# Modulated transformer block with differential and neighbourhood attention and gated feed-forward

A Trainium2 kernel in Tile, and a series of changes to it. Each change is traced through the code, then its result is given.

The kernel normalises and modulates x, then computes four differential-attention heads (`Da`) and four pairs of neighbourhood-attention heads (`Na`), eight query tiles each, followed by the output projection, a gated feed-forward network and a final norm. The operands of the large matmuls are split into a high and a low F32R part, and TensorE sums their products, mostly three per term, in PSUM. In the unit loop each step issues the next unit's `score`, the previous unit's `pv` and the current unit's `trans`, while `fill` interleaves queued generators that project the coming heads. Tiles share slots by tag (`big` 3, `small` 2, `qk` 2, `t8` 8, `w` 4), and the semaphores follow from the recorded data and slot dependencies. `InOrder` can add an edge from each matmul or transpose to the one before it in code; in this version `pin` is False throughout.

## The inputs

The reference program's inputs, by name, type and shape:

~~~text
x: float32 [1, 1024, 1024]
c: float32 [1, 1024]
w_ada: float32 [1, 1024, 6144]
b_ada: float32 [1, 6144]
g_mix: float32 [1, 1024]
w_in: float32 [1, 1024, 3072]
rpb: float32 [1, 8, 15, 31]
lambda_q1: float32 [1, 64]
lambda_k1: float32 [1, 64]
lambda_q2: float32 [1, 64]
lambda_k2: float32 [1, 64]
subln_w: float32 [1, 128]
w_out: float32 [1, 1024, 1024]
g_ffn: float32 [1, 1024]
w_gate_up: float32 [1, 1024, 5632]
w_down: float32 [1, 2816, 1024]
g_final: float32 [1024]
~~~

## The kernel

This version passes the check below.

~~~python
from contextlib import ExitStack
import ml_dtypes
import numpy as np
import concourse.bass as bass
import concourse.tile as tile
from concourse import mybir
from concourse._compat import with_exitstack
F32 = mybir.dt.float32
F32R = mybir.dt.float32r
BF16 = mybir.dt.bfloat16
F16 = mybir.dt.float16
AF = mybir.ActivationFunctionType
ALU = mybir.AluOpType
PSUM = bass.MemoryType.PSUM
DRAM = bass.MemoryType.DRAM
P = 128
D = 1024
S = 1024
NT = 8
KT = 8
DFF = 2816
NF = DFF // P
FG = 4
WB = 4
PIN = False
EPS = 1e-6
BIG = 1e30
FMAX = 3.4028234663852886e38
DOWN = 2.0 ** -40
LAMBDA_INIT = 0.8 - 0.6 * 1.0
SLOPES = [0.25, 0.0625, 0.015625, 0.00390625]
N_PAR = 65
def shape_constants():
    p = np.arange(P)
    pc, pr = p // 16, p % 16
    u, rk = np.arange(120), np.arange(16)
    dist = np.abs(64 * (pr[:, None, None] - rk[None, None, :]) + (pc[:, None, None] - (u[None, :, None] - 56)))
    dist = (SLOPES[0] * dist).reshape(P, 1920).astype(np.float16)
    def mask(i, j0, n):
        cq = 8 * i + pc
        ck = 8 * j0 + np.arange(n * 8)
        c0 = np.clip(cq - 8, 0, 48)
        r0 = np.clip(pr - 4, 0, 8)
        inc = (ck[None, :] >= c0[:, None]) & (ck[None, :] < c0[:, None] + 16)
        inr = (rk[None, :] >= r0[:, None]) & (rk[None, :] < r0[:, None] + 8)
        ok = inc[:, :, None] & inr[:, None, :]
        return np.where(ok, 0.0, BIG).reshape(P, n * P).astype(np.float32)
    masks = np.concatenate([mask(2, 1, 3), mask(0, 0, 2), mask(7, 6, 2)], axis=1).astype(ml_dtypes.bfloat16)
    eye = np.eye(P, dtype=np.float32)
    ident = np.concatenate([eye, eye[::-1]], axis=1)
    return {"dist": dist, "masks": masks, "ident": ident}
class InOrder:
    def __init__(self, tc, engine):
        self.tc, self.engine, self.last, self.pin = tc, engine, None, False
    def _next(self, ins):
        if self.pin and self.last is not None:
            self.after(ins, self.last)
        self.last = ins
        return ins
    def after(self, ins, first):
        self.tc.add_manual_dep(ins.ins, first.ins.name,
                               mybir.DependencyInfo(mybir.DependencyClass.NoSync, mybir.DependencyReason.DATA),
                               reason="order")
    def matmul(self, *args, **kw):
        return self._next(self.engine.matmul(*args, **kw))
    def transpose(self, *args, **kw):
        return self._next(self.engine.transpose(*args, **kw))
@with_exitstack
def block_kernel(ctx: ExitStack, tc: tile.TileContext, t: dict):
    nc = tc.nc
    V, A, G, PE, SY = nc.vector, nc.scalar, nc.gpsimd, InOrder(tc, nc.tensor), nc.sync
    x_v = t["x"].rearrange("(r c) d -> c r d", c=64)
    o_v = t["out"].rearrange("(r c) d -> c r d", c=64)
    wada_v = t["w_ada"].rearrange("(p j) n -> p j n", j=KT)
    win_v = t["w_in"].rearrange("(k p) n -> p k n", p=P)
    wout_v = t["w_out"].rearrange("(k p) n -> p k n", p=P)
    wgu_v = t["w_gate_up"].rearrange("(k p) n -> p k n", p=P)
    wdn_v = t["w_down"].rearrange("(f p) n -> f p n", p=P)
    cp = ctx.enter_context(tc.tile_pool(name="cp", bufs=1))
    gp = ctx.enter_context(tc.tile_pool(name="gp", bufs=1))
    sm = ctx.enter_context(tc.tile_pool(name="sm", bufs=1))
    ps = ctx.enter_context(tc.tile_pool(name="ps", bufs=1, space=PSUM))
    dr = ctx.enter_context(tc.tile_pool(name="dr", bufs=1, space=DRAM))
    def big(name):
        return ps.tile([P, 1024], F32, tag="big", bufs=3, name=name)
    def small(name):
        return ps.tile([P, 512], F32, tag="small", bufs=2, name=name)
    def raw_t(name):
        return gp.tile([P, 1024], F32, tag="raw", bufs=2, name=name)
    mx = ExitStack()
    qp_ = mx.enter_context(tc.tile_pool(name="qkp", bufs=2))
    mp = mx.enter_context(tc.tile_pool(name="mp", bufs=1))
    tp = ExitStack()
    dp = tp.enter_context(tc.tile_pool(name="dp", bufs=1))
    x_in = []
    ident2 = cp.tile([P, 256], F32, name="ident2")
    for i in range(NT):
        tag, nb = ("p", 4) if i < 4 else ("pt", 6)
        x_in.append(mp.tile([P, D], F32, tag=tag, bufs=nb, name=f"x{i}"))
        SY.dma_start(out=x_in[i], in_=x_v[8 * i:8 * i + 8])
        if i == 0:
            SY.dma_start(out=ident2, in_=t["ident"])
    ident, anti = ident2[:, 0:128], ident2[:, 128:256]
    silc = cp.tile([P, KT], F32, name="silc")
    G.dma_start(out=silc, in_=t["c"].rearrange("(p j) -> p j", j=KT))
    par = mp.tile([N_PAR, P], F32, tag="sq", bufs=4, name="par")
    G.dma_start(out=par, in_=t["rows"])
    ones = cp.tile([P, P], F32, name="ones")
    G.memset(ones, 1.0)
    mean_e = cp.tile([P, 1], F32, name="mean_e")
    G.memset(mean_e, 1.0 / P)
    mhalf = cp.tile([P, 8], F32, name="mhalf")
    G.memset(mhalf, -0.5)
    A.activation(out=silc, in_=silc, func=AF.Silu)
    cols = cp.tile([P, N_PAR], F32, name="cols")
    pp = small("pp")
    PE.transpose(pp[:, 0:N_PAR], par, ident[0:N_PAR, 0:N_PAR])
    V.tensor_copy(out=cols, in_=pp[:, 0:N_PAR])
    cols1 = cp.tile([P, KT], F32, name="cols1")
    V.tensor_scalar(out=cols1, in0=cols[:, 24:32], scalar1=1.0, scalar2=None, op0=ALU.add)
    subw = cp.tile([P, 1], F32, name="subw")
    V.tensor_scalar(out=subw, in0=cols[:, 64:65], scalar1=1.0 - LAMBDA_INIT, scalar2=None, op0=ALU.mult)
    AB = cp.tile([P, 2, 2, KT], F32, name="AB")
    gcol = cp.tile([P, 2, KT], F32, name="gcol")
    def rstd_of(ssq, name):
        r = sm.tile([P, 2], F32, tag="rstd", bufs=6, name=name)
        G.tensor_scalar(out=r[:, 0:1], in0=ssq, scalar1=1.0 / D, scalar2=EPS, op0=ALU.mult, op1=ALU.add)
        G.tensor_tensor(out=r[:, 1:2], in0=r[:, 0:1], in1=mhalf[:, 0:1], op=ALU.pow)
        return r[:, 1:2]
    def split_w(raw, pool, name, **kw):
        kw = kw or {"tag": "w", "bufs": WB}
        hi = pool.tile([P, 1024], F32R, name=f"{name}_h", **kw)
        lo = pool.tile([P, 1024], F32R, name=f"{name}_l", **kw)
        A.activation(out=hi, in_=raw, func=AF.Copy)
        G.tensor_tensor(out=lo, in0=raw, in1=hi.bitcast(F32), op=ALU.subtract)
        return hi, lo
    def modcols(acc, c0, ncol, dst, b0, g0, name):
        pm = small(name)
        for n in range(ncol):
            PE.matmul(pm[:, n:n + 1], acc[:, n * P:(n + 1) * P], ones[:, 0:1], start=True, stop=True)
        dst = dst[:, c0:c0 + ncol]
        V.tensor_tensor(out=dst, in0=pm[:, 0:ncol], in1=cols[:, b0 + c0:b0 + c0 + ncol], op=ALU.add)
        if g0 is not None:
            V.scalar_tensor_tensor(out=dst, in0=dst, scalar=1.0, in1=cols[:, g0 + c0:g0 + c0 + ncol],
                                   op0=ALU.add, op1=ALU.mult)
    MOD_DST = {2: (gcol[:, 0, :], None), 3: (AB[:, 1, 1, :], None), 4: (AB[:, 1, 0, :], 8), 5: (gcol[:, 1, :], None)}
    def bcast_cols(dst, src, pool, tag, nb, name):
        for n in range(2):
            dg = pool.tile([P, 512], F32, tag=tag, bufs=nb, name=f"{name}d{n}")
            pm = small(f"{name}b{n}")
            for e in range(4):
                V.tensor_scalar(out=dg[:, e * P:(e + 1) * P], in0=ident, scalar1=src[:, 4 * n + e:4 * n + e + 1],
                                scalar2=None, op0=ALU.mult)
                PE.matmul(pm[:, e * P:(e + 1) * P], ones, dg[:, e * P:(e + 1) * P], start=True, stop=True)
            A.activation(out=dst[:, n * 512:(n + 1) * 512], in_=pm, func=AF.Copy)
    o_dram = [dr.tile([P, S], F32, name=f"o_dram{c}") for c in range(8)]
    lamv = mp.tile([P, 4, 64], F32, tag="sq", bufs=4, name="lamv")
    lsrc = t["lambdas"]
    G.dma_start(out=lamv, in_=bass.AP(tensor=lsrc.tensor, offset=lsrc.offset, ap=[[0, P], [64, 4], [1, 64]]))
    lprod = mp.tile([P, 64], F32, tag="sq", bufs=4, name="lprod")
    lam = cp.tile([P, 4], F32, name="lam")
    for n in range(2):
        V.tensor_tensor_reduce(out=lprod, in0=lamv[:, 2 * n, :], in1=lamv[:, 2 * n + 1, :], scale=1.0, scalar=0.0,
                               op0=ALU.mult, op1=ALU.add, accum_out=lam[:, n:n + 1])
    A.activation(out=lam[:, 0:2], in_=lam[:, 0:2], func=AF.Exp)
    V.tensor_tensor(out=lam[:, 2:3], in0=lam[:, 1:2], in1=lam[:, 0:1], op=ALU.subtract)
    V.tensor_scalar(out=lam[:, 3:4], in0=lam[:, 2:3], scalar1=-LAMBDA_INIT, scalar2=None, op0=ALU.add)
    neglam = lam[:, 3:4]
    xT = [qp_.tile([P, 4, KT, P], F32, tag="qk", name=f"xT{b}") for b in range(2)]
    for i in range(NT):
        xt = x_in[i]
        junk = mp.tile([P, D], BF16, tag="sq", bufs=4, name=f"junk{i}")
        ssq = sm.tile([P, 1], F32, tag="ssq", bufs=4, name=f"ssq{i}")
        A.activation(out=junk, in_=xt, func=AF.Square, accum_out=ssq)
        r = rstd_of(ssq, f"rs{i}")
        V.tensor_scalar(out=xt, in0=xt, scalar1=r, scalar2=None, op0=ALU.mult)
        pt = big(f"xtp{i}")
        for k in range(KT):
            PE.transpose(pt[:, k * P:(k + 1) * P], xt[:, k * P:(k + 1) * P], ident)
        dst = xT[i // 4][:, i % 4, :, :].rearrange("p a b -> p (a b)")
        if i % 2:
            V.tensor_copy(out=dst, in_=pt)
        else:
            A.activation(out=dst, in_=pt, func=AF.Copy)
    QB, KB, VB = 1536, 2048, 2560
    plan = [("c", QB), ("c", KB), ("c", QB + P), ("h", VB), ("h", VB), ("c", KB + P), ("h", VB + 256), ("h", VB + 256)]
    plan += [("c", QB + 2 * P), ("c", KB + 2 * P), ("c", QB + 3 * P), ("c", KB + 3 * P), ("h", 1024), ("h", 1024)]
    plan += [("c", 0), ("c", 512), ("c", P), ("c", 512 + P), ("h", 1280), ("h", 1280), ("c", 2 * P), ("c", 512 + 2 * P)]
    plan += [("c", 3 * P), ("c", 512 + 3 * P)]
    loaded = []
    def load_next(pool=None, **kw):
        n = len(loaded)
        if n >= len(plan):
            return
        kind, c0 = plan[n]
        raw = raw_t(f"w{n}_r")
        if kind == "c":
            SY.dma_start(out=raw.rearrange("p (k n) -> p k n", k=KT), in_=win_v[:, :, c0:c0 + P])
        else:
            kh = 1 if plan[n - 1] == plan[n] else 0
            SY.dma_start(out=raw.rearrange("p (k n) -> p k n", k=4), in_=win_v[:, 4 * kh:4 * kh + 4, c0:c0 + 256])
        loaded.append(split_w(raw, pool or gp, f"w{n}", **kw))
    used = [0]
    def next_w():
        while len(loaded) <= used[0]:
            load_next()
        used[0] += 1
        return loaded[used[0] - 1]
    wada_t = []
    for k in range(KT):
        if k < 2:
            load_next()
        elif k == 2:
            load_next(mp, tag="pt", bufs=6)
        tag, src_pool = ("v", mp) if k < 2 else ("t8", gp)
        wt = src_pool.tile([P, KT, 256], F32, tag=tag, bufs=2 if k < 2 else 8, name=f"wada{k}")
        SY.dma_start(out=wt[:, :, 0:128], in_=wada_v[:, :, k * P:(k + 1) * P])
        SY.dma_start(out=wt[:, :, 128:256], in_=wada_v[:, :, D + k * P:D + (k + 1) * P])
        wada_t.append(wt)
    start_w = [next_w() for _ in range(3)]
    hh = [gp.tile([P, 2, S], F32R, tag="t8", bufs=8, name=f"hh{k}") for k in range(4)]
    hl = [gp.tile([P, 2, S], F32R, tag="t8", bufs=8, name=f"hl{k}") for k in range(4)]
    sps = [big(f"sps{n}") for n in range(3)]
    NDVE = 6
    def start_mod(k):
        acc = mp.tile([P, 256], F32, tag="sq", bufs=4, name=f"acc{k}")
        V.tensor_scalar(out=acc, in0=wada_t[k][:, 0, :], scalar1=silc[:, 0:1], scalar2=None, op0=ALU.mult)
        for j in range(1, NDVE):
            V.scalar_tensor_tensor(out=acc, in0=wada_t[k][:, j, :], scalar=silc[:, j:j + 1], in1=acc,
                                   op0=ALU.mult, op1=ALU.add)
        pm = small(f"mp{k}")
        for n in range(2):
            for j in range(NDVE, KT):
                PE.matmul(pm[:, n:n + 1], wada_t[k][:, j, n * P:(n + 1) * P], silc[:, j:j + 1],
                          start=(j == NDVE), stop=False)
            PE.matmul(pm[:, n:n + 1], acc[:, n * P:(n + 1) * P], ones[:, 0:1], start=False, stop=True)
        a_c, b_c = AB[:, 0, 0, k:k + 1], AB[:, 0, 1, k:k + 1]
        V.scalar_tensor_tensor(out=a_c, in0=pm[:, 1:2], scalar=cols1[:, k:k + 1], in1=cols[:, k:k + 1],
                               op0=ALU.add, op1=ALU.mult)
        V.tensor_tensor(out=b_c, in0=pm[:, 0:1], in1=cols[:, 16 + k:17 + k], op=ALU.add)
        hi, lo = hh[k // 2][:, k % 2, :], hl[k // 2][:, k % 2, :]
        for b in range(2):
            xs = xT[b][:, :, k, :]
            hb = hi[:, b * 512:(b + 1) * 512].rearrange("p (a b) -> p a b", a=4)
            lb = lo[:, b * 512:(b + 1) * 512].rearrange("p (a b) -> p a b", a=4)
            A.activation(out=hb, in_=xs, func=AF.Identity, scale=a_c, bias=b_c)
            V.tensor_scalar(out=xs, in0=xs, scalar1=a_c, scalar2=b_c, op0=ALU.mult, op1=ALU.add)
            G.tensor_tensor(out=lb, in0=xs, in1=hb.bitcast(F32), op=ALU.subtract)
    def start_mm(k):
        hi, lo = hh[k // 2][:, k % 2, :], hl[k // 2][:, k % 2, :]
        for n in range(3):
            w_h, w_l = start_w[n]
            sl = slice(k * P, (k + 1) * P)
            for ti, (w, h) in enumerate([(w_h, hi), (w_l, hi), (w_h, lo)]):
                for hf in range(2):
                    PE.matmul(sps[n][:, hf * 512:(hf + 1) * 512], w[:, sl], h[:, hf * 512:(hf + 1) * 512],
                              start=(k == 0 and ti == 0), stop=(k == KT - 1 and ti == 2))
    start_mod(0)
    start_mod(1)
    for k in range(KT):
        start_mm(k)
        if k + 2 < KT:
            start_mod(k + 2)
    heads = {}
    def qk_t(key, slot):
        if key not in heads:
            heads[key] = qp_.tile([P, 5, S], F32R, tag="qk", name=f"qk{key}")
        return heads[key][:, slot, :]
    def evac_q(src, key):
        s0, s1 = qk_t(key, 0), qk_t(key, 1)
        A.activation(out=s0[0:64, :], in_=src[0:64, :], func=AF.Copy, scale=-0.125)
        A.activation(out=s1[64:128, :], in_=src[64:128, :], func=AF.Copy, scale=-0.125)
        V.scalar_tensor_tensor(out=s0[64:128, :], in0=src[0:64, :], scalar=-0.125, in1=s0[0:64, :].bitcast(F32),
                               op0=ALU.mult, op1=ALU.subtract)
        V.scalar_tensor_tensor(out=s1[0:64, :], in0=src[64:128, :], scalar=-0.125, in1=s1[64:128, :].bitcast(F32),
                               op0=ALU.mult, op1=ALU.subtract)
        return s0, s1
    def evac_k(src, key):
        k0, k1, kl = qk_t(key, 2), qk_t(key, 3), qk_t(key, 4)
        A.activation(out=k0[0:64, :], in_=src[0:64, :], func=AF.Copy)
        A.activation(out=k1[64:128, :], in_=src[64:128, :], func=AF.Copy)
        SY.dma_start(out=k0[64:128, :].bitcast(F32), in_=k0[0:64, :].bitcast(F32))
        SY.dma_start(out=k1[0:64, :].bitcast(F32), in_=k1[64:128, :].bitcast(F32))
        V.tensor_tensor(out=kl[0:64, :], in0=src[0:64, :], in1=k0[0:64, :].bitcast(F32), op=ALU.subtract)
        V.tensor_tensor(out=kl[64:128, :], in0=src[64:128, :], in1=k1[64:128, :].bitcast(F32), op=ALU.subtract)
        return k0, k1, kl
    qkv = {}
    def gen_qk(kind, key, name):
        w_h, w_l = next_w()
        load_next()
        hd = key[1] + (4 if key[0][0] == "n" else 0)
        slot = qk_t(hd, 0 if kind == "q" else 2)
        mark = G.memset(slot[:, 0:1].bitcast(F32), 0.0)
        out = big(name)
        for k in range(KT):
            sl = slice(k * P, (k + 1) * P)
            hi, lo = hh[k // 2][:, k % 2, :], hl[k // 2][:, k % 2, :]
            for ti, (w, h) in enumerate([(w_h, hi), (w_h, lo), (w_l, hi)]):
                for hf in range(2):
                    mm = PE.matmul(out[:, hf * 512:(hf + 1) * 512], w[:, sl], h[:, hf * 512:(hf + 1) * 512],
                                   start=(k == 0 and ti == 0), stop=(k == KT - 1 and ti == 2))
                    if k == 0 and ti == 0 and hf == 0:
                        PE.after(mm, mark)
            yield 1.28
        qkv[key] = evac_q(out, hd) if kind == "q" else evac_k(out, hd)
    def gen_v(n, evac):
        ws = [next_w(), next_w()]
        load_next()
        for half in range(2):
            out = big(f"v{n}p{half}")
            for ii in range(4):
                i = half * 4 + ii
                for k in range(KT):
                    w_h, w_l = ws[k // 4]
                    sl = slice((k % 4) * 256, (k % 4 + 1) * 256)
                    hi = hh[k // 2][:, k % 2, i * P:(i + 1) * P]
                    lo = hl[k // 2][:, k % 2, i * P:(i + 1) * P]
                    for ti, (h, w) in enumerate([(hi, w_h), (lo, w_h), (hi, w_l)]):
                        PE.matmul(out[:, ii * 256:(ii + 1) * 256], h, w[:, sl],
                                  start=(k == 0 and ti == 0), stop=(k == KT - 1 and ti == 2))
                    if k % 2:
                        yield 0.65
            evac(n, half, out)
        qkv["vd", n] = True
    def v_tiles(n):
        return [mp.tile([P, NT, 256], F32R, tag="v", bufs=2, name=f"v{n}_{z}") for z in range(2)]
    v_dram = {n: [dr.tile([P, NT * 256], F32, name=f"vd{n}_{z}") for z in range(2)] for n in (1, 2, 3)}
    def v_evac_here(n, half, src):
        if half == 0:
            qkv["v", n] = v_tiles(n)
        vh, vl = qkv["v", n]
        s = src.rearrange("p (a b) -> p a b", a=4)
        sl = slice(4 * half, 4 * half + 4)
        A.activation(out=vh[:, sl, :], in_=s, func=AF.Copy)
        V.tensor_tensor(out=vl[:, sl, :], in0=s, in1=vh[:, sl, :].bitcast(F32), op=ALU.subtract)
    def v_evac_away(n, half, src):
        for c in range(2):
            vh = mp.tile([P, 512], F32R, tag="sq", bufs=4, name=f"vsh{n}_{half}{c}")
            vl = mp.tile([P, 512], F32R, tag="sq", bufs=4, name=f"vsl{n}_{half}{c}")
            s = src[:, c * 512:(c + 1) * 512]
            A.activation(out=vh, in_=s, func=AF.Copy)
            V.tensor_tensor(out=vl, in0=s, in1=vh.bitcast(F32), op=ALU.subtract)
            c0 = half * 1024 + c * 512
            for z, vz in enumerate((vh, vl)):
                SY.dma_start(out=v_dram[n][z][:, c0:c0 + 512], in_=vz.bitcast(F32))
    def v_back(n):
        need(("vd", n))
        vt = v_tiles(n)
        for z in range(2):
            if n < 2:
                SY.dma_start(out=vt[z].rearrange("p a b -> p (a b)").bitcast(F32), in_=v_dram[n][z])
            else:
                for a in range(2):
                    dst = vt[a].rearrange("p j (m z b) -> p j m z b", m=2, z=2)[:, :, :, z, :].bitcast(F32)
                    src = v_dram[n][z].rearrange("p (j a m b) -> p j a m b", j=NT, a=2, m=2)[:, :, a, :, :]
                    for m in range(2):
                        SY.dma_start(out=dst[:, :, m, :], in_=src[:, :, m, :])
        qkv["v", n] = vt
    def tables(pr):
        tb = []
        for m in range(2):
            h = 2 * pr + m
            if "np" not in qkv:
                tp.close()
                qkv["np"] = np_ = mx.enter_context(tc.tile_pool(name="np", bufs=1, reuse_waits="tile"))
                qkv["masks"] = np_.tile([P, 896], BF16, name="masks")
                SY.dma_start(out=qkv["masks"], in_=t["masks"])
            npool, masks = qkv["np"], qkv["masks"]
            tbh = npool.tile([P, 896], F32, tag="tb", bufs=2, name=f"tb{h}")
            tz = tbh[:, 512:896]
            z = t["rpb"]
            SY.dma_start(out=tz, in_=bass.AP(tensor=z.tensor, offset=z.offset + 512 * h, ap=[[1, P], [1, 384]]))
            tpz = small(f"tpz{h}")
            PE.matmul(tpz[:, 0:384], anti, tz, start=True, stop=True)
            for d0, s0, n in ((0, 0, 384), (384, 128, 256), (640, 0, 256)):
                V.scalar_tensor_tensor(out=tbh[:, d0:d0 + n], in0=tpz[:, s0:s0 + n], scalar=-1.0,
                                       in1=masks[:, d0:d0 + n], op0=ALU.mult, op1=ALU.add)
            tb.append(tbh)
        qkv["tb", pr] = tb
    def gen_mod(which, n):
        dst, g0 = MOD_DST[which]
        acc = mp.tile([P, 512], F32, tag="acc", bufs=1, name=f"acc{which}{n}")
        c0 = which * D + 512 * n
        for j in range(KT):
            raw = mp.tile([P, 512], F32, tag="mraw", bufs=1, name=f"wm{which}{n}{j}")
            SY.dma_start(out=raw, in_=wada_v[:, j, c0:c0 + 512])
            A.activation(out=raw if j else acc, in_=raw, func=AF.Copy, scale=silc[:, j:j + 1])
            if j:
                G.tensor_tensor(out=acc, in0=raw, in1=acc, op=ALU.add)
            if j < KT - 1:
                yield
        modcols(acc, 4 * n, 4, dst, 16 + 8 * which, g0, f"mvp{which}{n}")
        yield
    queue = []
    def fill(us):
        while us > 0 and queue:
            try:
                us -= next(queue[0][1])
            except StopIteration:
                queue.pop(0)
    def need(key):
        while key not in qkv and queue:
            fill(0.01)
        assert key in qkv, key
    def add(key, gen):
        queue.append((key, gen))
    def scores(dst, m, qs, ks, kl, qsl, ksl):
        lo, hi = (0, 64) if m == 0 else (64, 128)
        PE.matmul(dst, qs[:, qsl], ks[:, ksl], start=True, stop=False)
        PE.matmul(dst, qs[lo:hi, qsl], kl[lo:hi, ksl], start=False, stop=True)
    def p_t(name):
        return mp.tile([P, S], F32, tag="p", bufs=4, name=name)
    def pt_t(name):
        return mp.tile([P, 4, 256], F32R, tag="pt", bufs=6, name=name)
    def o_stage(c):
        return mp.tile([P, 512], F32, tag="sq", bufs=4, name=f"o{c}")
    dist = dp.tile([P, 1920], F16, name="dist")
    SY.dma_start(out=dist, in_=t["dist"])
    class Da:
        def __init__(self, h, i):
            self.h, self.i = h, i
        def score(self):
            h, i = self.h, self.i
            if i == 0:
                need(("q", h)), need(("k", h))
                if h:
                    V.tensor_scalar(out=dist, in0=dist, scalar1=0.25, scalar2=None, op0=ALU.mult)
            q, k = qkv["q", h], qkv["k", h]
            self.st = sm.tile([P, 8], F32, tag="st", bufs=12, name=f"st{h}_{i}")
            self.p = []
            for m in range(2):
                s = big(f"s{h}_{i}_{m}")
                for n in range(2):
                    scores(s[:, n * 512:(n + 1) * 512], m, q[m], k[m], k[2],
                           slice(i * P, (i + 1) * P), slice(n * 512, (n + 1) * 512))
                pr = p_t(f"p{h}_{i}_{m}")
                d0 = (56 - 8 * i) * 16
                V.tensor_tensor_reduce(out=pr, in0=s, in1=dist[:, d0:d0 + 1024], scale=1.0, scalar=BIG,
                                       op0=ALU.add, op1=ALU.min, accum_out=self.st[:, m:m + 1])
                A.activation(out=pr, in_=pr, func=AF.Exp, scale=-1.0, bias=self.st[:, m:m + 1],
                             accum_out=self.st[:, 2 + m:3 + m])
                self.p.append(pr)
        def trans(self, ats):
            h, i, st, p = self.h, self.i, self.st, self.p
            e = i % 2
            if e == 0:
                ats[h, i // 2] = [[pt_t(f"at{z}{h}_{i // 2}_{b}") for b in range(2)] for z in "hl"]
            at_h, at_l = ats[h, i // 2]
            V.reciprocal(out=st[:, 4:5], in_=st[:, 3:4])
            V.scalar_tensor_tensor(out=st[:, 5:6], in0=st[:, 2:3], scalar=neglam, in1=st[:, 4:5],
                                   op0=ALU.mult, op1=ALU.mult)
            V.scalar_tensor_tensor(out=p[0], in0=p[1], scalar=st[:, 5:6], in1=p[0], op0=ALU.mult, op1=ALU.add)
            tps = big(f"at{h}_{i}")
            for j in range(KT):
                PE.transpose(tps[:, j * P:(j + 1) * P], p[0][:, j * P:(j + 1) * P], ident)
            for b in range(2):
                src = tps[:, b * 512:(b + 1) * 512].rearrange("p (a b) -> p a b", a=4)
                hi, lo = at_h[b][:, :, e * P:(e + 1) * P], at_l[b][:, :, e * P:(e + 1) * P]
                A.activation(out=hi, in_=src, func=AF.Copy)
                if b:
                    full = mp.tile([P, 4, P], F32, tag="sq", bufs=4, name=f"full{h}_{i}")
                    A.activation(out=full, in_=src, func=AF.Copy)
                    G.tensor_tensor(out=lo, in0=full, in1=hi.bitcast(F32), op=ALU.subtract)
                else:
                    V.tensor_tensor(out=lo, in0=src, in1=hi.bitcast(F32), op=ALU.subtract)
        def pv(self, ats, pvs):
            h, i = self.h, self.i
            if i % 2 == 0:
                return
            if h == 0:
                need(("vd", 0))
            vh, vl = qkv["v", h // 2]
            vsl = slice((h % 2) * P, (h % 2 + 1) * P)
            at_h, at_l = ats[h, i // 2]
            half, qp = i // 4, (i // 2) % 2
            if qp == 0:
                pvs[h, half] = small(f"pv{h}_{half}")
            dst = pvs[h, half][:, qp * 256:(qp + 1) * 256]
            for j in range(KT):
                for ti, (a, b) in enumerate([(vh, at_h), (vh, at_l), (vl, at_h)]):
                    PE.matmul(dst, a[:, j, vsl], b[j // 4][:, j % 4, :], start=(j == 0 and ti == 0),
                              stop=(j == KT - 1 and ti == 2))
            if qp == 1:
                self.sq = mp.tile([P, 512], F32, tag="sq", bufs=4, name=f"sq{h}_{half}")
                self.us = mp.tile([P, 512], F32, tag="sq", bufs=4, name=f"us{h}_{half}")
                A.activation(out=self.sq, in_=pvs[h, half], func=AF.Square, scale=DOWN)
                A.activation(out=self.us, in_=pvs[h, half], func=AF.Copy, scale=subw)
        def norm(self, units):
            h, i = self.h, self.i
            if i % 4 != 3:
                return
            half = i // 4
            ms = small(f"ms{h}_{half}")
            for e in range(4):
                PE.matmul(ms[:, e:e + 1], self.sq[:, e * P:(e + 1) * P], mean_e, start=True, stop=True)
            r = sm.tile([P, 20], F32, tag="rda", bufs=2, name=f"rda{h}_{half}")
            s2, cap, mse, rs = r[:, 0:4], r[:, 4:8], r[:, 8:12], r[:, 12:16]
            for e in range(4):
                st = units[h, half * 4 + e].st
                V.tensor_tensor(out=s2[:, e:e + 1], in0=st[:, 2:3], in1=st[:, 2:3], op=ALU.mult)
            V.tensor_scalar(out=cap, in0=s2, scalar1=FMAX * DOWN * DOWN / P, scalar2=None, op0=ALU.mult)
            V.scalar_tensor_tensor(out=mse, in0=s2, scalar=EPS * DOWN * DOWN, in1=ms[:, 0:4], op0=ALU.mult, op1=ALU.add)
            V.tensor_tensor(out=cap, in0=cap, in1=ms[:, 0:4], op=ALU.is_ge)
            G.tensor_tensor(out=rs, in0=mse, in1=mhalf[:, 0:4], op=ALU.pow)
            V.scalar_tensor_tensor(out=rs, in0=rs, scalar=DOWN, in1=cap, op0=ALU.mult, op1=ALU.mult)
            dg = mp.tile([P, 512], F32, tag="sq", bufs=4, name=f"dg{h}_{half}")
            for e in range(4):
                V.tensor_scalar(out=dg[:, e * P:(e + 1) * P], in0=ident, scalar1=rs[:, e:e + 1], scalar2=None,
                                op0=ALU.mult)
            self.dg = dg
        def finish(self):
            h, i = self.h, self.i
            if i % 4 != 3:
                return
            half = i // 4
            bc = small(f"bc{h}_{half}")
            for e in range(4):
                PE.matmul(bc[:, e * P:(e + 1) * P], ones, self.dg[:, e * P:(e + 1) * P], start=True, stop=True)
            o = o_stage(f"{h}_{half}")
            V.tensor_tensor(out=o, in0=self.us, in1=bc, op=ALU.mult)
            SY.dma_start(out=o_dram[4 + h][:, half * 512:(half + 1) * 512], in_=o)
    class Na:
        def __init__(self, pr, i):
            self.h, self.i = 4 + pr, i
            self.pr = pr
        def score(self):
            pr, i = self.pr, self.i
            if i == 0:
                need(("nq", pr)), need(("nk", pr)), tables(pr)
            q, k, tb = qkv["nq", pr], qkv["nk", pr], qkv["tb", pr]
            j0, j1 = max(i - 1, 0), min(i + 1, 7)
            self.nk, self.j0 = (j1 - j0 + 1) * P, j0
            nk = self.nk
            d0 = 384 if i == 0 else (640 if i == 7 else 0)
            s = big(f"ns{pr}_{i}")
            self.st = st = sm.tile([P, 8], F32, tag="st", bufs=12, name=f"nst{pr}_{i}")
            self.p = p = mp.tile([P, 2, 384], F32, tag="p", bufs=4, name=f"np{pr}_{i}")
            for m in range(2):
                scores(s[:, m * 512:m * 512 + nk], m, q[m], k[m], k[2],
                       slice(i * P, (i + 1) * P), slice(j0 * P, j0 * P + nk))
            for m in range(2):
                V.tensor_tensor_reduce(out=p[:, m, 0:nk], in0=s[:, m * 512:m * 512 + nk],
                                       in1=tb[m][:, d0:d0 + nk], scale=1.0, scalar=BIG,
                                       op0=ALU.add, op1=ALU.min, accum_out=st[:, m:m + 1])
                A.activation(out=p[:, m, 0:nk], in_=p[:, m, 0:nk], func=AF.Exp, scale=-1.0,
                             bias=st[:, m:m + 1], accum_out=st[:, 2 + m:3 + m])
        def trans(self, ats):
            pr, i, st, p, nk, j0 = self.pr, self.i, self.st, self.p, self.nk, self.j0
            qp, e = i // 2, i % 2
            if e == 0:
                ats[self.h, qp] = [[pt_t(f"pt{z}{pr}_{qp}_{m}") for m in range(2)] for z in "hl"]
                for z in ats[self.h, qp][0] + ats[self.h, qp][1]:
                    if qp > 0:
                        G.memset(z[:, 0, 128:256].bitcast(F32), 0.0)
                    if qp < 3:
                        G.memset(z[:, 3, 0:128].bitcast(F32), 0.0)
            pt_h, pt_l = ats[self.h, qp]
            V.reciprocal(out=st[:, 4:6], in_=st[:, 2:4])
            for m in range(2):
                V.tensor_scalar(out=p[:, m, 0:nk], in0=p[:, m, 0:nk], scalar1=st[:, 4 + m:5 + m], scalar2=None,
                                op0=ALU.mult)
            tps = big(f"nt{pr}_{i}")
            for m in range(2):
                for j in range(nk // P):
                    PE.transpose(tps[:, m * 512 + j * P:m * 512 + (j + 1) * P], p[:, m, j * P:(j + 1) * P], ident)
            sl = j0 - (2 * qp - 1)
            for m in range(2):
                src = tps[:, m * 512:m * 512 + nk].rearrange("p (a b) -> p a b", b=P)
                dsl = (slice(None), slice(sl, sl + nk // P), slice(e * P, (e + 1) * P))
                A.activation(out=pt_h[m][dsl], in_=src, func=AF.Copy)
                V.tensor_tensor(out=pt_l[m][dsl], in0=src, in1=pt_h[m][dsl].bitcast(F32), op=ALU.subtract)
        def pv(self, ats, pvs):
            pr, i = self.pr, self.i
            if i % 2 == 0:
                return
            vt = qkv["v", 2 + pr // 2][pr % 2]
            qp = i // 2
            pt_h, pt_l = ats[self.h, qp]
            pv = small(f"npv{pr}_{qp}")
            js = [jj for jj in range(4) if 0 <= 2 * qp - 1 + jj <= 7]
            for m in range(2):
                for jj in js:
                    for ti, pt in enumerate((pt_h, pt_l)):
                        PE.matmul(pv[:, m * 256:(m + 1) * 256], vt[:, 2 * qp - 1 + jj, m * P:(m + 1) * P], pt[m][:, jj, :],
                                  start=(jj == js[0] and ti == 0), stop=(jj == js[-1] and ti == 1))
            if qp % 2 == 0:
                pvs[self.h, "o"] = o_stage(f"n{pr}_{qp}")
            o = pvs[self.h, "o"]
            for m in range(2):
                here, there = slice(64 * m, 64 * m + 64), slice(64 - 64 * m, 128 - 64 * m)
                dst = o[here, (qp % 2) * 256:(qp % 2 + 1) * 256]
                A.activation(out=dst, in_=pv[there, m * 256:(m + 1) * 256], func=AF.Copy)
                V.tensor_tensor(out=dst, in0=pv[here, m * 256:(m + 1) * 256], in1=dst, op=ALU.add)
            if qp % 2:
                SY.dma_start(out=o_dram[pr][:, (qp // 2) * 512:(qp // 2 + 1) * 512], in_=o)
        def norm(self, units):
            pass
        def finish(self):
            pass
    def enqueue(h):
        if h == 0:
            add(0, gen_v(0, v_evac_here))
            add(0, gen_qk("k", ("k", 1), "k1"))
            add(0, gen_v(1, v_evac_away))
        elif h < 3:
            add(0, gen_qk("q", ("q", h + 1), f"q{h + 1}"))
            add(0, gen_qk("k", ("k", h + 1), f"k{h + 1}"))
            if h == 2:
                add(0, gen_v(2, v_evac_away))
        elif h < 7:
            pr = h - 3
            add(0, gen_qk("q", ("nq", pr), f"nq{pr}"))
            add(0, gen_qk("k", ("nk", pr), f"nk{pr}"))
            if h == 4:
                add(0, gen_v(3, v_evac_away))
    def gen_mods():
        for which in (2, 3, 4, 5):
            for n in range(2):
                yield from gen_mod(which, n)
    mods = gen_mods()
    ORD = [4, 5, 6, 7, 0, 1, 2, 3]
    oh, ol, wo = [], [], [[], []]
    def load_o(n):
        if n == 0:
            for z, lst in (("h", oh), ("l", ol)):
                for a in range(2):
                    lst.append([gp.tile([P, 4, 512], F32R, tag="t8", bufs=8, name=f"o{z}{a}{b}") for b in range(2)])
        raw = raw_t(f"oraw{n}")
        SY.dma_start(out=raw, in_=o_dram[ORD[n]])
        for b in range(2):
            dh, dl = oh[n // 4][b][:, n % 4, :], ol[n // 4][b][:, n % 4, :]
            A.activation(out=dh, in_=raw[:, b * 512:(b + 1) * 512], func=AF.Copy)
            G.tensor_tensor(out=dl, in0=raw[:, b * 512:(b + 1) * 512], in1=dh.bitcast(F32), op=ALU.subtract)
    def load_wo(dh, n2, split):
        raw = raw_t(f"wo{dh}_{n2}r")
        for a in range(2):
            SY.dma_start(out=raw[:, a * 512:(a + 1) * 512], in_=wout_v[:, ORD[2 * n2 + a], dh * 512:(dh + 1) * 512])
        wo[dh].append(split(raw, f"wo{dh}_{n2}"))
    def gen_late():
        for n in range(4):
            load_o(n)
            yield
        load_wo(0, 0, lambda raw, nm: split_w(raw, gp, nm))
        load_o(4)
        yield
        load_wo(0, 1, lambda raw, nm: split_w(raw, gp, nm))
        load_o(5)
        yield
        load_o(6)
        yield
    late = gen_late()
    FILL = [41.0, 31.0, 31.0, 31.0, 31.0, 31.0, 22.0, 0.0]
    qkv["q", 0], qkv["k", 0] = evac_q(sps[0], 0), evac_k(sps[1], 0)
    qkv["q", 1] = evac_q(sps[2], 1)
    seq = [Da(h, i) for h in range(4) for i in range(NT)] + [Na(pr, i) for pr in range(4) for i in range(NT)]
    units = {(u.h, u.i): u for u in seq}
    ats, pvs = {}, {}
    enqueue(0)
    PE.pin = PIN
    seq[0].score()
    for n, u in enumerate(seq):
        step = FILL[u.h] / NT
        nx = seq[n + 1] if n + 1 < len(seq) else None
        if nx and nx.i == 0:
            enqueue(nx.h)
        late_score = nx and nx.i == 0 and nx.h >= 4
        if nx and not late_score:
            nx.score()
        if n >= 1:
            seq[n - 1].pv(ats, pvs)
            if u.i == 0 and u.h % 2 == 0:
                v_back(u.h // 2)
        if n >= 2:
            seq[n - 2].norm(units)
        if n >= 3:
            seq[n - 3].finish()
        fill(step / 2)
        next(mods, None)
        if u.h == 7:
            next(late, None)
        u.trans(ats)
        if late_score:
            nx.score()
        fill(step / 2)
    for _ in mods:
        pass
    while queue:
        fill(1)
    seq[-1].pv(ats, pvs)
    for _ in late:
        pass
    PE.pin = False
    mx.close()
    wl = ctx.enter_context(tc.tile_pool(name="wl", bufs=8, reuse_waits="tile"))
    lp = ctx.enter_context(tc.tile_pool(name="lp", bufs=1, reuse_waits="tile"))
    pairs = [2]
    def split_l(raw, name):
        n = pairs[0] % 6
        pairs[0] += 1
        if n < 2:
            return split_w(raw, gp, name)
        return split_w(raw, wl, name, tag="w")
    x1 = [lp.tile([P, D], F32, name=f"x1_{i}") for i in range(NT)]
    load_wo(0, 2, split_l)
    load_wo(0, 3, split_l)
    load_o(7)
    gtm = lp.tile([P, D], F32, tag="gt", bufs=1, name="gtm")
    bcast_cols(gtm, gcol[:, 0, :], lp, "sil", 3, "gtm")
    ssq2 = sm.tile([P, NT], F32, tag="ssq2", bufs=1, name="ssq2")
    h2h = [[None, None], [None, None]]
    h2l = [[None, None], [None, None]]
    for b, (pool, tag, nb) in enumerate([(lp, "o", 4), (gp, "t8", 8)]):
        for kh in range(2):
            h2h[kh][b] = pool.tile([P, 4, 512], F32R, tag=tag, bufs=nb, name=f"h2h{kh}{b}")
            h2l[kh][b] = pool.tile([P, 4, 512], F32R, tag=tag, bufs=nb, name=f"h2l{kh}{b}")
    def norm2_pair(ip):
        b, xn = ip // 2, []
        for i in (2 * ip, 2 * ip + 1):
            r = rstd_of(ssq2[:, i:i + 1], f"r2_{i}")
            xt = lp.tile([P, D], F32, tag="dt", bufs=2, name=f"xn{i}")
            V.tensor_scalar(out=xt, in0=x1[i], scalar1=r, scalar2=None, op0=ALU.mult)
            xn.append(xt)
        for kp in range(4):
            tp2 = small(f"n2t{ip}_{kp}")
            for kk in range(2):
                k = 2 * kp + kk
                for ii in range(2):
                    PE.transpose(tp2[:, (2 * kk + ii) * P:(2 * kk + ii + 1) * P], xn[ii][:, k * P:(k + 1) * P], ident)
            tt = lp.tile([P, 512], F32, tag="sil", bufs=3, name=f"n2v{ip}_{kp}")
            for kk in range(2):
                k = 2 * kp + kk
                a_c, b_c = AB[:, 1, 0, k:k + 1], AB[:, 1, 1, k:k + 1]
                csl = slice((ip % 2) * 256, (ip % 2 + 1) * 256)
                hi, lo = h2h[k // 4][b][:, k % 4, csl], h2l[k // 4][b][:, k % 4, csl]
                src, tv = tp2[:, kk * 256:(kk + 1) * 256], tt[:, kk * 256:(kk + 1) * 256]
                A.activation(out=hi, in_=src, func=AF.Identity, scale=a_c, bias=b_c)
                V.tensor_scalar(out=tv, in0=src, scalar1=a_c, scalar2=b_c, op0=ALU.mult, op1=ALU.add)
                eng = G if kk else V
                eng.tensor_tensor(out=lo, in0=tv, in1=hi.bitcast(F32), op=ALU.subtract)
    for dh in range(2):
        for n2 in range(len(wo[dh]), 4):
            load_wo(dh, n2, split_l)
        for ip in range(4):
            out = big(f"mo{dh}_{ip}")
            for e in range(2):
                i = 2 * ip + e
                dst = out[:, e * 512:(e + 1) * 512]
                isl = slice((i % 4) * P, (i % 4 + 1) * P)
                for n in range(8):
                    w_h, w_l = wo[dh][n // 2]
                    wsl = slice((n % 2) * 512, (n % 2 + 1) * 512)
                    a_h, a_l = oh[n // 4][i // 4][:, n % 4, isl], ol[n // 4][i // 4][:, n % 4, isl]
                    for ti, (a, w) in enumerate([(a_h, w_h), (a_l, w_h), (a_h, w_l)]):
                        PE.matmul(dst, a, w[:, wsl], start=(n == 0 and ti == 0), stop=(n == 7 and ti == 2))
                dsl = slice(dh * 512, (dh + 1) * 512)
                if dh == 0:
                    SY.dma_start(out=x1[i], in_=x_v[8 * i:8 * i + 8])
                tt = lp.tile([P, 512], F32, tag="sil", bufs=3, name=f"mt{dh}_{i}")
                V.tensor_tensor(out=tt, in0=dst, in1=gtm[:, dsl], op=ALU.mult)
                V.tensor_tensor(out=x1[i][:, dsl], in0=x1[i][:, dsl], in1=tt, op=ALU.add)
                if dh == 1:
                    junk = lp.tile([P, D], BF16, tag="sil", bufs=3, name=f"junk2_{i}")
                    A.activation(out=junk, in_=x1[i], func=AF.Square, accum_out=ssq2[:, i:i + 1])
            if dh == 1 and ip:
                norm2_pair(ip - 1)
    def gu_chunk(c0, name):
        raw = raw_t(f"{name}_r")
        SY.dma_start(out=raw.rearrange("p (k n) -> p k n", k=KT), in_=wgu_v[:, :, c0:c0 + P])
        return split_l(raw, name)
    first = NF % FG or FG
    groups = [list(range(first))] + [list(range(f, f + FG)) for f in range(first, NF, FG)]
    for gi, fs in enumerate(groups):
        ah = [gp.tile([P, 4, 512], F32R, tag="t8", bufs=8, name=f"ah{gi}_{b}") for b in range(2)]
        al = [gp.tile([P, 4, 512], F32R, tag="t8", bufs=8, name=f"al{gi}_{b}") for b in range(2)]
        order = [(fi, b) for fi in range(len(fs)) for b in range(2)]
        if gi == 0:
            order[1], order[2] = order[2], order[1]
        w_of = {}
        for fi, b in order:
            f = fs[fi]
            if fi not in w_of:
                w_of[fi] = gu_chunk(f * P, f"wg{f}"), gu_chunk(DFF + f * P, f"wu{f}")
            gu = big(f"gu{f}_{b}")
            for n, w2 in enumerate(w_of[fi]):
                dst = gu[:, n * 512:(n + 1) * 512]
                for k in range(KT):
                    sl = slice(k * P, (k + 1) * P)
                    hi, lo = h2h[k // 4][b][:, k % 4, :], h2l[k // 4][b][:, k % 4, :]
                    for ti, (w, hx) in enumerate([(w2[0], hi), (w2[0], lo), (w2[1], hi)]):
                        PE.matmul(dst, w[:, sl], hx, start=(k == 0 and ti == 0), stop=(k == KT - 1 and ti == 2))
            if (gi, fi, b) == (0, 0, 0):
                norm2_pair(3)
            sg = lp.tile([P, 512], F32, tag="sil", bufs=3, name=f"sg{f}_{b}")
            A.activation(out=sg, in_=gu[:, 0:512], func=AF.Silu)
            V.tensor_tensor(out=sg, in0=sg, in1=gu[:, 512:1024], op=ALU.mult)
            A.activation(out=ah[b][:, fi, :], in_=sg, func=AF.Copy)
            V.tensor_tensor(out=al[b][:, fi, :], in0=sg, in1=ah[b][:, fi, :].bitcast(F32), op=ALU.subtract)
        if gi == 0:
            gtf = lp.tile([P, D], F32, tag="gt", bufs=1, name="gtf")
            bcast_cols(gtf, gcol[:, 1, :], lp, "sil", 3, "gtf")
        wd = []
        for f in fs:
            raw = raw_t(f"wd{f}_r")
            SY.dma_start(out=raw, in_=wdn_v[f])
            wd.append(split_l(raw, f"wd{f}"))
        if gi == len(groups) - 1:
            gfin = raw_t("gfin")
            gs = t["g_final"]
            SY.dma_start(out=gfin, in_=bass.AP(tensor=gs.tensor, offset=gs.offset, ap=[[0, P], [1, D]]))
        for i in range(NT):
            out = big(f"dn{gi}_{i}")
            isl = slice((i % 4) * P, (i % 4 + 1) * P)
            for dh in range(2):
                dst = out[:, dh * 512:(dh + 1) * 512]
                for fi in range(len(fs)):
                    a_h, a_l = ah[i // 4][:, fi, isl], al[i // 4][:, fi, isl]
                    for ti, (a, w) in enumerate([(a_h, wd[fi][0]), (a_l, wd[fi][0]), (a_h, wd[fi][1])]):
                        PE.matmul(dst, a, w[:, dh * 512:(dh + 1) * 512], start=(fi == 0 and ti == 0),
                                  stop=(fi == len(fs) - 1 and ti == 2))
            dt_ = lp.tile([P, D], F32, tag="dt", bufs=2, name=f"dt{gi}_{i}")
            V.tensor_tensor(out=dt_, in0=out, in1=gtf, op=ALU.mult)
            V.tensor_tensor(out=x1[i], in0=x1[i], in1=dt_, op=ALU.add)
            if gi == len(groups) - 1:
                junk = lp.tile([P, D], BF16, tag="sil", bufs=3, name=f"junk3_{i}")
                ssq = sm.tile([P, 1], F32, tag="ssq", bufs=4, name=f"ssq3_{i}")
                A.activation(out=junk, in_=x1[i], func=AF.Square, accum_out=ssq)
                r = rstd_of(ssq, f"r3_{i}")
                V.scalar_tensor_tensor(out=x1[i], in0=x1[i], scalar=r, in1=gfin, op0=ALU.mult, op1=ALU.mult)
                SY.dma_start(out=o_v[8 * i:8 * i + 8], in_=x1[i])
_PARAMS = ["x", "c", "w_ada", "b_ada", "g_mix", "w_in", "rpb", "lambda_q1", "lambda_k1", "lambda_q2", "lambda_k2",
           "subln_w", "w_out", "g_ffn", "w_gate_up", "w_down", "g_final"]
def lay_out(inputs):
    a = {}
    for n in _PARAMS:
        v = np.asarray(inputs[n])
        a[n] = np.ascontiguousarray(v if n == "g_final" else v[0])
    z = np.pad(a["rpb"].transpose(0, 2, 1), ((0, 0), (0, 0), (0, 1))).reshape(8, 496)
    a["rpb"] = np.ascontiguousarray(np.pad(z, ((0, 0), (8, 8))))
    a["rows"] = np.concatenate([a.pop(n).reshape(-1, P) for n in ("g_mix", "g_ffn", "b_ada", "subln_w")])
    a["lambdas"] = np.stack([a.pop(n) for n in ("lambda_q1", "lambda_k1", "lambda_q2", "lambda_k2")])
    a.update(shape_constants())
    return a
def kernel(**inputs):
    import concourse.bacc as bacc
    from concourse.bass_utils import run_bass_kernel_spmd as run
    nc = bacc.Bacc("TRN2", target_bir_lowering=False, num_devices=1)
    arrays, args = {}, {}
    for n, a in lay_out(inputs).items():
        arrays[f"in_{n}_dram"] = a
        args[n] = nc.dram_tensor(f"in_{n}_dram", a.shape, mybir.dt.from_np(a.dtype), kind="ExternalInput").ap()
    out = nc.dram_tensor("out_0_dram", (S, D), F32, kind="ExternalOutput").ap()
    args["out"] = out
    with tile.TileContext(nc, schedule_with_timeline_sim=True) as tc:
        block_kernel(tc, args)
    r = run(nc, [arrays], core_ids=[0])
    return r.results[0]["out_0_dram"].reshape(1, S, D)
~~~

## The check

Each version is built for the chip and then run in the instruction-level simulator with its race detector on. The run must end, and the outputs must be finite and agree with the reference within bounds. A version can fail by a data race (a PSUM bank conflict among them), a semaphore race, a deadlock, NaN or inf, wrong values, a read of memory that it has not written, or a refusal by the build. The simulator fills memory that was never written with NaN and refuses most reads of bytes that still belong to an earlier tile. Tile gives a tile its slot at its first write; tiles of one tag take their slots in the order in which the code first writes them, while other ready work may be reordered; a deadlock over slots is found when the kernel is built.

## Change 1, to the kernel above

~~~diff
--- before.py
+++ after.py
@@ -689,7 +689,6 @@
     seq[-1].pv(ats, pvs)
     for _ in late:
         pass
-    PE.pin = False
     mx.close()
     wl = ctx.enter_context(tc.tile_pool(name="wl", bufs=8, reuse_waits="tile"))
     lp = ctx.enter_context(tc.tile_pool(name="lp", bufs=1, reuse_waits="tile"))
@@ -850,7 +849,7 @@
         args[n] = nc.dram_tensor(f"in_{n}_dram", a.shape, mybir.dt.from_np(a.dtype), kind="ExternalInput").ap()
     out = nc.dram_tensor("out_0_dram", (S, D), F32, kind="ExternalOutput").ap()
     args["out"] = out
-    with tile.TileContext(nc, schedule_with_timeline_sim=True) as tc:
+    with tile.TileContext(nc) as tc:
         block_kernel(tc, args)
     r = run(nc, [arrays], core_ids=[0])
     return r.results[0]["out_0_dram"].reshape(1, S, D)
~~~

The change deletes the `PE.pin = False` line after the unit loop and builds the `TileContext` without `schedule_with_timeline_sim=True`. Two things are to be checked: whether `PE.pin` has the same value at every matmul and transpose without the deleted line, and whether the default scheduler's order of unpinned PE work lets every `big`, `small`, `qk` and `t8` tile get its slot.

`InOrder.__init__` stores False in `pin`, and `PE.pin = PIN` stores False again before the first score. The deleted line wrote the same value, and no other line sets it. `_next` therefore adds no edge at any matmul or transpose, while the direct call `PE.after(mm, mark)` stays.

Tiles of one tag take slots in code order, so a waiting tile is blocked only by tiles written earlier. In the unit loop, in code order, at most one generator's `out` and one score or transpose tile are live at a time, two of three `big` slots. One `pvs` tile and one short-lived tile fill the two `small` slots. The `mark` memset of head h+2 comes after head h's last score, which leaves one live `qk` tile of two.

`t8` begins with six `wada` tiles, `hh[0]` and `hl[0]`. `start_mod(2)` frees one slot for `hh[1]`; `hl[1]` takes the slot of `wada3`, whose readers in `start_mod(3)` do not need `hl[1]`. Pairs 4/5 and 6/7 follow the same count. Later, `oh` and `ol` are first written after the last reader of `hh` and `hl`, the `t8` tiles of `h2h` and `h2l` after the last reader of `oh` and `ol`, and each group's four `ah` and `al` tiles after the down projection of the group before. Every holder can finish, whichever ready work goes first.

Verdict: it passes the check.

Result: the version passed the check.

## Change 2, on top of change 1

~~~diff
--- before.py
+++ after.py
@@ -22,7 +22,6 @@
 NF = DFF // P
 FG = 4
 WB = 4
-PIN = False
 EPS = 1e-6
 BIG = 1e30
 FMAX = 3.4028234663852886e38
@@ -51,7 +50,7 @@
     return {"dist": dist, "masks": masks, "ident": ident}
 class InOrder:
     def __init__(self, tc, engine):
-        self.tc, self.engine, self.last, self.pin = tc, engine, None, False
+        self.tc, self.engine, self.last, self.pin = tc, engine, None, True
     def _next(self, ins):
         if self.pin and self.last is not None:
             self.after(ins, self.last)
@@ -656,7 +655,6 @@
     units = {(u.h, u.i): u for u in seq}
     ats, pvs = {}, {}
     enqueue(0)
-    PE.pin = PIN
     seq[0].score()
     for n, u in enumerate(seq):
         step = FILL[u.h] / NT
~~~

The change removes `PIN` and its assignment and starts `InOrder` with `pin` true, so all matmuls and transposes are chained in code order. Two things are to be checked: whether each `t8` slot that `start_mm` needs is freed by `start_mod` work earlier in the chain, and whether no chained instruction of `score`, `pv`, `trans` or `fill` waits for a slot that only later PE work frees.

Six `wada` tiles, `hh[0]` and `hl[0]` fill the eight `t8` slots. The end of `wada2`'s reads in `start_mod(2)` frees a slot for `hh[1]`, and `hl[1]` needs that of `wada3`. In the chain `start_mod(3)` follows `start_mm(1)`, which of the `t8` tiles reads only `hh[0]` and `hl[0]`, and precedes `start_mm(2)`, the first reader of `hl[1]`. `start_mod(5)` and `start_mod(7)` stand likewise before `start_mm(4)` and `start_mm(6)`.

In the unit loop `Da.score` needs two `p` slots and `Na.score` one, beside the at most two of the current unit; the unit before gave its own back in its `trans`. `pv` of the finished pair precedes the `trans` that takes four of six `pt` slots. `fill` writes head h+2's `qk` tile after head h's last score. `tables(0)` closes `dp` after `Da(3, 7).score`, and later tables follow the previous pair's last score.

`gen_v` prefetches a third `w` pair against four slots, but that pair waits only for `gen_v`'s own matmuls, and its readers come later in the chain. No chained instruction waits on a later one.

Verdict: it passes the check.

Result: the version passed the check.

## Change 3, on top of change 2

~~~diff
--- before.py
+++ after.py
@@ -355,7 +355,7 @@
                     for m in range(2):
                         SY.dma_start(out=dst[:, :, m, :], in_=src[:, :, m, :])
         qkv["v", n] = vt
-    def tables(pr):
+    def gen_tables(pr):
         tb = []
         for m in range(2):
             h = 2 * pr + m
@@ -376,6 +376,7 @@
                                        in1=masks[:, d0:d0 + n], op0=ALU.mult, op1=ALU.add)
             tb.append(tbh)
         qkv["tb", pr] = tb
+        yield 0.7
     def gen_mod(which, n):
         dst, g0 = MOD_DST[which]
         acc = mp.tile([P, 512], F32, tag="acc", bufs=1, name=f"acc{which}{n}")
@@ -525,7 +526,7 @@
         def score(self):
             pr, i = self.pr, self.i
             if i == 0:
-                need(("nq", pr)), need(("nk", pr)), tables(pr)
+                need(("nq", pr)), need(("nk", pr)), need(("tb", pr))
             q, k, tb = qkv["nq", pr], qkv["nk", pr], qkv["tb", pr]
             j0, j1 = max(i - 1, 0), min(i + 1, 7)
             self.nk, self.j0 = (j1 - j0 + 1) * P, j0
@@ -610,6 +611,7 @@
             pr = h - 3
             add(0, gen_qk("q", ("nq", pr), f"nq{pr}"))
             add(0, gen_qk("k", ("nk", pr), f"nk{pr}"))
+            add(0, gen_tables(pr))
             if h == 4:
                 add(0, gen_v(3, v_evac_away))
     def gen_mods():
@@ -658,11 +660,10 @@
     seq[0].score()
     for n, u in enumerate(seq):
         step = FILL[u.h] / NT
-        nx = seq[n + 1] if n + 1 < len(seq) else None
-        if nx and nx.i == 0:
-            enqueue(nx.h)
-        late_score = nx and nx.i == 0 and nx.h >= 4
-        if nx and not late_score:
+        if n + 1 < len(seq):
+            nx = seq[n + 1]
+            if nx.i == 0:
+                enqueue(nx.h)
             nx.score()
         if n >= 1:
             seq[n - 1].pv(ats, pvs)
@@ -677,8 +678,6 @@
         if u.h == 7:
             next(late, None)
         u.trans(ats)
-        if late_score:
-            nx.score()
         fill(step / 2)
     for _ in mods:
         pass
~~~

The change turns `tables` into a queued generator `gen_tables` and issues every next unit's score before the current unit's `trans`. Two things are to be checked: whether `tp.close()` in `gen_tables` comes after the last `Da.score` that reads `dist`, and whether both `tb` slots have had their last `Na.score` reader earlier in the pinned PE order when the next pair's tables take them.

`enqueue(3)` queues `gen_tables(0)` behind nq0 and nk0, with 24 of `gen_v(2)`'s 32 yields spent. Half a step is 31/16 = 1.9375: three yields of 0.65 or two of 1.28. nk0 therefore ends in the first `fill` of step n = 28, and the tables run in that same call. Scores are then issued up to `Da(3, 5)`; `Da(3, 6)` and `Da(3, 7)` have yet to read `dist` when `tp.close()` runs.

`np` opens in `dp`'s place, and even with `reuse_waits="tile"` the DMA into the `tz` of a `tb` tile that lies on `dist`'s bytes waits for `dist`'s last reduction, in `Da(3, 7).score`. The `tpz` matmul of that table waits for its `tz`. The pin holds the matmuls that this reduction needs behind `tpz`, which closes the circle. `heads[3]` and `heads[4]` keep both `qk` slots, so the memset for `heads[5]` gets none.

`gen_tables(1)` runs at n = 35, before `Na(0, 5)` to `Na(0, 7)` read the two `tb` tiles: a second circle. The first is met first, because the first pair's tables are never written.

Verdict: it deadlocks.

Result: the version deadlocked.

~~~text
DeadlockException: Deadlock detected!
Tile qk5_3722 (needed by I-3723, InstMemset from kernel.py::292) is waiting for a slot of tag 'qk' of pool 'qkp' (bufs=2); all of that tag's slots are held by qk3_2235, qk4_3162.
Tile v2_0_3816 (needed by I-3818, InstDMACopy from kernel.py::356) is waiting for a slot of tag 'v' of pool 'mp' (bufs=2); all of that tag's slots are held by v1_0_2335, v1_1_2336.
Tile wm401_3929 (needed by I-3930, InstDMACopy from kernel.py::386) is waiting for a slot of tag 'mraw' of pool 'mp' (bufs=1); all of that tag's slots are held by wm400_3839.
Tile acc40_3838 (needed by I-3841, InstActivation from kernel.py::387) is waiting for a slot of tag 'acc' of pool 'mp' (bufs=1); all of that tag's slots are held by acc31_3171.
[cut]
~~~

## Change 4, to the kernel above

~~~diff
--- before.py
+++ after.py
@@ -51,7 +51,7 @@
     return {"dist": dist, "masks": masks, "ident": ident}
 class InOrder:
     def __init__(self, tc, engine):
-        self.tc, self.engine, self.last, self.pin = tc, engine, None, False
+        self.tc, self.engine, self.last, self.pin = tc, engine, None, True
     def _next(self, ins):
         if self.pin and self.last is not None:
             self.after(ins, self.last)
@@ -689,7 +689,6 @@
     seq[-1].pv(ats, pvs)
     for _ in late:
         pass
-    PE.pin = False
     mx.close()
     wl = ctx.enter_context(tc.tile_pool(name="wl", bufs=8, reuse_waits="tile"))
     lp = ctx.enter_context(tc.tile_pool(name="lp", bufs=1, reuse_waits="tile"))
~~~

The change starts `InOrder` with `pin` true and deletes the final `PE.pin = False`, while `PE.pin = PIN` before the first score stays. Two things are to be checked: whether the chained `start_mod` and `start_mm` matmuls need only `t8` slots freed by earlier work in the chain, and whether PE work after `PE.pin = PIN`, through the tail, has the edges it needs.

In the front, `wada` tiles 2 to 7 take six of eight `t8` slots, and `hh[0]` and `hl[0]` take the rest. The chain runs `start_mod(0)`, `start_mod(1)`, `start_mm(0)`, `start_mod(2)`, `start_mm(1)`, `start_mod(3)`, `start_mm(2)`. `hh[1]` gets the slot of `wada2`, and `hl[1]` that of `wada3`, whose matmul readers stand before `start_mm(2)`. `hl[2]` and `hl[3]` depend in the same way on `start_mod(5)` and `start_mod(7)`, chained before `start_mm(4)` and `start_mm(6)`. After `start_mod(7)` both `xT` tiles have had their last reader, so `heads[0]` and `heads[1]` get the two `qk` slots, and the three `sps` tiles can be evacuated.

`PE.pin = PIN` then stores False. `_next` tests `self.pin` before it calls `after`, so from the first score on it only updates `last`. The deleted line stored False once more, hence the tail is unpinned too. That work keeps its data and slot dependencies and the direct `PE.after(mm, mark)`, exactly the edges it had before the diff.

Verdict: it passes the check.

Result: the version passed the check.
